# Startup block of zero-operand matmul chains and Vector/GpSimd elementwise loops added before the input loads

A Trainium2 kernel in Tile, reviewed for correctness before it was run.

## The reference

~~~python
import jax, jax.numpy as jnp
from jax import lax
import numpy as np
D_MODEL = 2048
BATCH = 1
SEQ = 256
DEPTH = 1
DEC_BATCH = 8
DEC_SEQ = 4
PAST_LEN = 2048
PAGE_SIZE = 128
D_CONV = D_MODEL // 2
CONV_A_WIDTH = 3
N_HEADS = 8
HEAD_DIM = 128
D_GDN = N_HEADS * HEAD_DIM
GDN_CONV_WIDTH = 4
CHUNK = 64
D_FF = 4 * D_MODEL
ALPHA = (2 * DEPTH) ** 0.25
BETA_INIT = (8 * DEPTH) ** -0.25
LN_EPS = 1e-5
NORM_EPS = 1e-6
SPLITS = (D_CONV, D_CONV, D_CONV, D_GDN, D_GDN, D_GDN, D_GDN, N_HEADS, N_HEADS, D_MODEL, D_MODEL)
D_PROJ = sum(SPLITS)
kernel_name = 'hybrid_shortconv_gdn_deepnorm_step'
def layer_norm(x, g, b):
    xf = x.astype(jnp.float32)
    mu = jnp.mean(xf, -1, keepdims=True)
    var = jnp.mean(jnp.square(xf - mu), -1, keepdims=True)
    return ((xf - mu) * lax.rsqrt(var + LN_EPS) * g.astype(jnp.float32) + b.astype(jnp.float32)).astype(x.dtype)
def l2norm(x):
    xf = x.astype(jnp.float32)
    return xf * lax.rsqrt(jnp.sum(xf * xf, -1, keepdims=True) + NORM_EPS)
def causal_depthwise_conv(u, buf, w):
    K = w.shape[0]
    L = u.shape[1]
    full = jnp.concatenate([buf.astype(u.dtype), u], axis=1)
    out = sum(full[:, j:j + L] * w[j] for j in range(K))
    return out, full[:, -(K - 1):]
def gated_delta_rule(q, k, v, g, beta, S0):
    Bsz, L, H, DK = q.shape
    DV = v.shape[-1]
    C = min(CHUNK, L)
    Lp = -(-L // C) * C
    pad = Lp - L
    if pad:
        padf = lambda a: jnp.pad(a, [(0, 0), (0, pad)] + [(0, 0)] * (a.ndim - 2))
        q, k, v, g, beta = padf(q), padf(k), padf(v), padf(g), padf(beta)
    N = Lp // C
    def chunks(a):
        return a.reshape(Bsz, N, C, H, -1).transpose(1, 0, 3, 2, 4)
    qc = chunks(q * (DK ** -0.5))
    kc = chunks(k)
    vc = chunks(v)
    gc = chunks(g[..., None])[..., 0]
    bc = chunks(beta[..., None])
    gcum = jnp.cumsum(gc, axis=-1)
    idx = jnp.arange(C)
    causal = idx[:, None] >= idx[None, :]
    strict = idx[:, None] > idx[None, :]
    diff = gcum[..., :, None] - gcum[..., None, :]
    decay = jnp.where(causal, jnp.exp(jnp.where(causal, diff, 0.0)), 0.0)
    kb = kc * bc
    M = jnp.where(strict, jnp.einsum('nbhid,nbhjd->nbhij', kb, kc) * decay, 0.0)
    eye = jnp.eye(C, dtype=jnp.float32)
    T = lax.linalg.triangular_solve(eye + M, jnp.broadcast_to(eye, M.shape),
                                    left_side=True, lower=True, unit_diagonal=True)
    u = T @ (vc * bc)
    w = T @ (kb * jnp.exp(gcum)[..., None])
    attn = jnp.einsum('nbhid,nbhjd->nbhij', qc, kc) * decay
    glast = gcum[..., -1:]
    kdec = kc * jnp.exp(glast - gcum)[..., None]
    qdec = qc * jnp.exp(gcum)[..., None]
    def step(S, xs):
        qd, kd, u_c, w_c, a_c, gl = xs
        v_new = u_c - w_c @ S
        o = qd @ S + a_c @ v_new
        S = S * jnp.exp(gl)[..., None] + jnp.einsum('bhcd,bhce->bhde', kd, v_new)
        return S, o
    S, o = lax.scan(step, S0, (qdec, kdec, u, w, attn, glast))
    o = o.transpose(1, 0, 3, 2, 4).reshape(Bsz, Lp, H, DV)[:, :L]
    return o, S
def hybrid_layer(x, conv_a_buf, gdn_buf, S0, w_in, conv_a_w, gdn_conv_w, a_log, dt_bias, gdn_norm_w,
                 w_a_out, w_b_out, w_o, ln1_g, ln1_b, w_up, w_down, ln2_g, ln2_b):
    Bsz, L, _ = x.shape
    proj = x @ w_in
    split_points = np.cumsum(SPLITS)[:-1].tolist()
    gB, gC, h, q, k, v, z, b_logit, a_logit, m_a, m_b = jnp.split(proj, split_points, axis=-1)
    conv_out, new_conv_a = causal_depthwise_conv(gC * h, conv_a_buf, conv_a_w)
    y_a = (gB * conv_out) @ w_a_out
    qkv, new_gdn_buf = causal_depthwise_conv(jnp.concatenate([q, k, v], -1), gdn_buf, gdn_conv_w)
    q, k, v = jnp.split(jax.nn.silu(qkv), 3, axis=-1)
    hs = (Bsz, L, N_HEADS, HEAD_DIM)
    qh = l2norm(q.reshape(hs))
    kh = l2norm(k.reshape(hs))
    vh = v.reshape(hs).astype(jnp.float32)
    beta = jax.nn.sigmoid(b_logit.astype(jnp.float32))
    g = -jnp.exp(a_log.astype(jnp.float32)) * jax.nn.softplus(a_logit.astype(jnp.float32) + dt_bias.astype(jnp.float32))
    o, S = gated_delta_rule(qh, kh, vh, g, beta, S0.astype(jnp.float32))
    o = o * lax.rsqrt(jnp.mean(o * o, -1, keepdims=True) + NORM_EPS) * gdn_norm_w.astype(jnp.float32)
    o = o * jax.nn.silu(z.reshape(hs).astype(jnp.float32))
    y_b = o.reshape(Bsz, L, D_GDN).astype(x.dtype) @ w_b_out
    merged = jax.nn.sigmoid(m_a) * y_a + jax.nn.sigmoid(m_b) * y_b
    x = layer_norm(ALPHA * x + merged @ w_o, ln1_g, ln1_b)
    hid = jnp.square(jax.nn.relu(x @ w_up))
    x = layer_norm(ALPHA * x + hid @ w_down, ln2_g, ln2_b)
    return x, new_conv_a, new_gdn_buf, S.astype(S0.dtype)
def run_trunk(x, st_conv_a, st_gdn_conv, st_gdn, w_in, conv_a_w, gdn_conv_w, a_log, dt_bias, gdn_norm_w,
              w_a_out, w_b_out, w_o, ln1_g, ln1_b, w_up, w_down, ln2_g, ln2_b):
    ca, cg, sg = [], [], []
    for l in range(DEPTH):
        x, c1, c2, s = hybrid_layer(x, st_conv_a[l], st_gdn_conv[l], st_gdn[l], w_in[l], conv_a_w[l], gdn_conv_w[l],
                                    a_log[l], dt_bias[l], gdn_norm_w[l], w_a_out[l], w_b_out[l], w_o[l],
                                    ln1_g[l], ln1_b[l], w_up[l], w_down[l], ln2_g[l], ln2_b[l])
        ca.append(c1)
        cg.append(c2)
        sg.append(s)
    return x, jnp.stack(ca), jnp.stack(cg), jnp.stack(sg)
def setup_inputs(seed: int = 0) -> dict:
    key = jax.random.key(seed)
    ks = jax.random.split(key, 24)
    f32 = jnp.float32
    nrm = lambda k, shape, s: jax.random.normal(k, shape, f32) * s
    col_scale = jnp.concatenate([
        jnp.ones((2 * D_CONV,), f32), jnp.full((D_CONV,), BETA_INIT, f32),
        jnp.ones((2 * D_GDN,), f32), jnp.full((D_GDN,), BETA_INIT, f32),
        jnp.ones((D_GDN + 2 * N_HEADS + 2 * D_MODEL,), f32)])
    dt = jnp.exp(jax.random.uniform(ks[5], (DEPTH, N_HEADS), f32, np.log(1e-3), np.log(1e-1)))
    return {
        'x_prompt': nrm(ks[0], (BATCH, SEQ, D_MODEL), 1.0),
        'x_sample': nrm(ks[1], (DEC_BATCH, DEC_SEQ, D_MODEL), 1.0),
        'state_conv_a': nrm(ks[2], (DEPTH, DEC_BATCH, CONV_A_WIDTH - 1, D_CONV), 1.0),
        'state_gdn_conv': nrm(ks[3], (DEPTH, DEC_BATCH, GDN_CONV_WIDTH - 1, 3 * D_GDN), 1.0),
        'state_gdn': nrm(ks[4], (DEPTH, DEC_BATCH, N_HEADS, HEAD_DIM, HEAD_DIM), 0.1),
        'w_in': nrm(ks[6], (DEPTH, D_MODEL, D_PROJ), D_MODEL ** -0.5) * col_scale,
        'conv_a_w': nrm(ks[7], (DEPTH, CONV_A_WIDTH, D_CONV), CONV_A_WIDTH ** -0.5),
        'gdn_conv_w': nrm(ks[8], (DEPTH, GDN_CONV_WIDTH, 3 * D_GDN), GDN_CONV_WIDTH ** -0.5),
        'a_log': jnp.log(jax.random.uniform(ks[9], (DEPTH, N_HEADS), f32, 1.0, 16.0)),
        'dt_bias': dt + jnp.log(-jnp.expm1(-dt)),
        'gdn_norm_w': 1.0 + nrm(ks[10], (DEPTH, HEAD_DIM), 0.02),
        'w_a_out': nrm(ks[11], (DEPTH, D_CONV, D_MODEL), BETA_INIT * D_CONV ** -0.5),
        'w_b_out': nrm(ks[12], (DEPTH, D_GDN, D_MODEL), BETA_INIT * D_GDN ** -0.5),
        'w_o': nrm(ks[13], (DEPTH, D_MODEL, D_MODEL), BETA_INIT * D_MODEL ** -0.5),
        'ln1_g': 1.0 + nrm(ks[14], (DEPTH, D_MODEL), 0.02),
        'ln1_b': nrm(ks[15], (DEPTH, D_MODEL), 0.02),
        'w_up': nrm(ks[16], (DEPTH, D_MODEL, D_FF), BETA_INIT * D_MODEL ** -0.5),
        'w_down': nrm(ks[17], (DEPTH, D_FF, D_MODEL), BETA_INIT * D_FF ** -0.5),
        'ln2_g': 1.0 + nrm(ks[18], (DEPTH, D_MODEL), 0.02),
        'ln2_b': nrm(ks[19], (DEPTH, D_MODEL), 0.02),
    }
def reference(x_prompt, x_sample, state_conv_a, state_gdn_conv, state_gdn, w_in, conv_a_w, gdn_conv_w, a_log,
              dt_bias, gdn_norm_w, w_a_out, w_b_out, w_o, ln1_g, ln1_b, w_up, w_down, ln2_g, ln2_b):
    bp = x_prompt.shape[0]
    dtp = x_prompt.dtype
    z_conv_a = jnp.zeros((DEPTH, bp, CONV_A_WIDTH - 1, D_CONV), dtp)
    z_gdn_conv = jnp.zeros((DEPTH, bp, GDN_CONV_WIDTH - 1, 3 * D_GDN), dtp)
    z_gdn = jnp.zeros((DEPTH, bp, N_HEADS, HEAD_DIM, HEAD_DIM), dtp)
    y_prompt, new_conv_a_prompt, new_gdn_conv_prompt, new_gdn_prompt = run_trunk(
        x_prompt, z_conv_a, z_gdn_conv, z_gdn, w_in, conv_a_w, gdn_conv_w, a_log, dt_bias, gdn_norm_w,
        w_a_out, w_b_out, w_o, ln1_g, ln1_b, w_up, w_down, ln2_g, ln2_b)
    y_sample, new_conv_a_sample, new_gdn_conv_sample, new_gdn_sample = run_trunk(
        x_sample, state_conv_a, state_gdn_conv, state_gdn, w_in, conv_a_w, gdn_conv_w, a_log, dt_bias, gdn_norm_w,
        w_a_out, w_b_out, w_o, ln1_g, ln1_b, w_up, w_down, ln2_g, ln2_b)
    return (y_prompt, y_sample, new_conv_a_prompt, new_gdn_conv_prompt, new_gdn_prompt,
            new_conv_a_sample, new_gdn_conv_sample, new_gdn_sample)
_drawn_inputs = setup_inputs
def setup_inputs(seed=0):
    import zlib
    import numpy as np
    out = dict(_drawn_inputs(seed))
    spreads = {}
    factors = {'gdn_norm_w': 32.5, 'ln1_g': 7.372, 'ln1_b': 7.294, 'ln2_g': 8.091, 'ln2_b': 8.28}
    for name, (base, spread) in spreads.items():
        noise = np.random.default_rng([zlib.crc32(name.encode()), seed]).standard_normal(out[name].shape)
        drawn = base * np.exp(spread * noise) if base else spread * noise
        out[name] = __import__('jax').numpy.asarray(drawn.astype(out[name].dtype))
    for name, factor in factors.items():
        out[name] = (out[name] * factor).astype(out[name].dtype)
    return out
~~~

## The kernel before

This version passed the check below.

Parts that the change does not touch are left out, as marked.

~~~python
from contextlib import ExitStack
import numpy as np
import concourse.bass as bass
import concourse.tile as tile
from concourse import mybir
from concourse._compat import with_exitstack
F32 = mybir.dt.float32
F32R = mybir.dt.float32r
I32 = mybir.dt.int32
AF = mybir.ActivationFunctionType
ALU = mybir.AluOpType
PSUM = bass.MemoryType.PSUM
P = 128
D = 2048
NP_ = 256
NS = 32
NT = NP_ + NS
NX = NT + 2
KT = D // P
H = 8
DFF = 8192
ALPHA = 2.0 ** 0.25
LN_EPS = 1e-5
NORM_EPS = 1e-6
INV_D = 1.0 / D
C_GB, C_GC, C_H, C_Q, C_K, C_V, C_Z, C_BA, C_MA, C_MB = (
    0, 1024, 2048, 3072, 4096, 5120, 6144, 7168, 7184, 9232)
GW = 256
KB = 4
AHEAD = 3
# ... lines 31 to 85 left out
CF, CF_AT, CI, CI_AT = _constants()
@with_exitstack
def hybrid_kernel(ctx: ExitStack, tc: tile.TileContext, A):
    nc = tc.nc
    ctx.enter_context(tc.manual_schedule())
    def pool(name, bufs=1, **kw):
        return ctx.enter_context(tc.tile_pool(name=name, bufs=bufs, **kw))
# ... lines 93 to 103 left out
    def gtile():
        n = nm("g")
        return gp.tile([P, 512], F32, tag="g", name=n)
# ... lines 107 to 117 left out
    MUL, ADD, SUB, MIN, MAX = ALU.mult, ALU.add, ALU.subtract, ALU.min, ALU.max
    w_in = A["w_in"][0]
    blocks = []
    def add_group(W, col0, row0, nk, acts, evac, width=NT, cols=GW):
        kb = KB * GW // cols
        gi = dict(W=W, col0=col0, acts=acts, evac=evac, width=width, cols=cols, kb=kb)
# ... lines 124 to 130 left out
    def load(i, steps=(), between=()):
# ... lines 132 to 134 left out
        t = wp.tile([P, KB, GW], F32, tag="raw", name=nm("raw"))
# ... lines 136 to 145 left out
    def split_hi(i, step=KB):
        if i < len(blocks):
            his[i] = wp.tile([P, KB, GW], F32R, tag="hi", name=nm("hi"))
            for k in range(0, KB, step):
                act.copy(his[i][:, k:k + step], raw[i][:, k:k + step])
    def split_lo(i, step=KB):
        if i < len(blocks):
            los[i] = wp.tile([P, KB, GW], F32R, tag="lo", name=nm("lo"))
# ... lines 154 to 156 left out
    def matmuls(i):
# ... lines 158 to 161 left out
        if first:
            for m in members:
                m["ps"] = acp.tile([P, 2, 512], F32, tag="acc", name=nm("acc"))
# ... lines 165 to 187 left out
    NE, NL = CF_AT["early"], CF_AT["late"]
    cf = cp.tile([P, NE], F32, name="cf")
    ci = cp.tile([P, CI.shape[1]], I32, name="ci")
    ao0 = ap_.tile([P, 2, H, NT], F32, tag="ao", name="ao0").rearrange("p a h t -> p (a h t)")
# ... lines 192 to 203 left out
    xh = xp.tile([P, KT, NT], F32R, tag="XH", name="xh")
    xl = xp.tile([P, KT, NT], F32R, tag="XL", name="xl")
    hw = cp.tile([P, 24, 28], F32, name="hw")
    hwa = cp.tile([P, 8, 19], F32, name="hwa")
    lnp = cp.tile([P, 33], F32, name="lnp")
    wbar = ao0[:, NL - NE:NL - NE + 16 * KT].rearrange("p (k c) -> p k c", c=16)
    arow = cp.tile([P, 2, 8], F32, name="arow")
    epsc = cp.tile([P, 3], F32, name="epsc")
    hmr = cp.tile([P, P], F32R, name="hmr")
    sums_d = dp.tile([4, 2, 256], F32, name="sums_d")
    srow_d = dp.tile([2, 4, 32], F32, name="srow_d")
    four_d = [dp.tile([32, 4, 4], F32, name=f"four_d{G}") for G in range(2)]
    half_d = [[dp.tile([8, 16, 64], F32, name=f"half_d{G}{h}") for h in range(2)] for G in range(2)]
    stBA = cp.tile([P, 32, 32], F32, name="stBA")
# ... lines 218 to 221 left out
    def conv_evac(sec, G, p):
        def piece(t):
# ... lines 224 to 240 left out
            def f2(ps):
# ... lines 242 to 247 left out
                else:
                    side_ = hh % 2 if sec == 1 else 1 - hh % 2
                    act.activation(gd["kq", G][:, hh, :, side_, :],
                                   cv[:, 0:NP_].rearrange("p (c x) -> p c x", c=4), AF.Silu)
# ... lines 252 to 270 left out
    kqv_groups(0)
    wide0 = dict(W=w_in, col0=C_K, acts=acts_x, pair=(blocks[0][0], blocks[4][0]), width=NT, cols=2 * GW, kb=KB // 2)
    blocks[0:8] = [(wide0, KB // 2 * P * u, KB // 2 * u, u == 0, False) for u in range(4)] + [
        blocks[4 * (u % 2) + 2 + u // 2] for u in range(4)]
    def h_evac(p):
        def f(ps):
            hs = gd["pool"].tile([P, 2, NT], F32, tag="hs", name=nm("hs"))
# ... lines 278 to 323 left out
    def z_evac(p):
        def f(ps):
            sz = gd["pool"].tile([P, 2, NT], F32, tag="hs", name=nm("sz"))
# ... lines 327 to 329 left out
        idle = lambda ps: None
        return [idle, idle, idle, f] if p == 2 else [f]
    mark["z"] = len(blocks)
    for p in range(4):
        add_group(w_in, C_Z + GW * p, 0, KT, acts_x, z_evac(p))
    mark["merge"] = len(blocks)
    def sig_evac(ps):
        sg = ph["pool"].tile([P, 2, NT], F32, tag="sg", name=nm("sg"), bufs=2)
# ... lines 338 to 343 left out
    def yb_evac(p):
        def f(ps):
            if p == 0:
                ph["mh"] = ph["pool"].tile([P, KT, NT], F32R, tag="R1", name="mh")
                ph["ml"] = ph["pool"].tile([P, KT, NT], F32R, tag="R2", name="ml")
            s = slice(2 * p, 2 * p + 2)
            t = ph["pool"].tile([P, 2, NT], F32, tag="yt", name=nm("yt"), bufs=2)
            tt(t, ps[:, :, 0:NT], ph["sg"], MUL)
# ... lines 352 to 361 left out
    def wo_evac(p):
        q = slice(2 * p, 2 * p + 2)
        def resid(ps):
            pl = ph["pool"]
            if p == 0:
                ph["dl"] = pl.tile([P, KT, NX], F32R, tag="R3", name="dl")
                ph["dh"] = pl.tile([P, KT, NX], F32R, tag="R4", name="dh")
                t = ap_.tile([P, 2, H, NT], F32, tag="ao", name="lns").rearrange("p a h t -> p (a h) t")
# ... lines 370 to 376 left out
            ph["s"] = pl.tile([P, 2, NT], F32, tag="yt", name=nm("s"), bufs=2)
# ... lines 378 to 391 left out
        def scaled(ps):
            dd, qa, da = ph["s"], ph["qa"], ph["da"]
            sd = ph["pool"].tile([P, 2, NT], F32, tag="sg", name=nm("sd"), bufs=2)
# ... lines 395 to 399 left out
        def sums(ps):
# ... lines 401 to 404 left out
            else:
                s2 = ph["pool"].tile([P, 2, NT], F32, tag="sg", name=nm("sq"), bufs=2)
# ... lines 407 to 419 left out
    def high_low(src, tag):
        t = ph["pool"].tile([P, 2, NT], F32R, tag=tag, name=nm("hl"), bufs=2)
        act.copy(t[:, 0], src)
        tt(t[:, 1], src, t[:, 0], SUB)
        return t
    def row_sums(out, hl):
# ... lines 426 to 432 left out
    def norms(ps):
# ... lines 434 to 443 left out
        ph["acc"] = ph["pool"].tile([P, KT, NT], F32, tag="R1", name="acc")
    def normal(p):
        tl = {}
        q = slice(2 * p, 2 * p + 2)
        def f():
            _, _, av, nb = ph["ln"]
            t = ph["pool"].tile([P, 2, NT], F32, tag="yt", name=nm("x1"), bufs=2)
# ... lines 451 to 456 left out
        def f2():
            t = tl["t"]
            for u in range(2):
                k = 2 * p + u
                act.activation(t[:, u, :], t[:, u, :], AF.Identity, bias=lnp[:, 16 + k:17 + k])
            act.mul(ph["acc"][:, q, :], t, ALPHA)
        def f3():
            t, h = tl["t"], ph["dh"][:, q, 0:NT]
# ... lines 465 to 469 left out
    def up_evac(c, p):
        tl = {}
        def f(ps):
            pl = ph["pool"]
            _, _, av, nb = ph["ln"]
            if p == 0:
                ph["hh"] = xp.tile([P, KT, NT], F32R, tag="XH", name=nm("hh"))
                ph["hl"] = xp.tile([P, KT, NT], F32R, tag="XL", name=nm("hl"))
            s = slice(2 * p, 2 * p + 2)
            r = pl.tile([P, 2, NT], F32, tag="sg", name=nm("r"), bufs=2)
            q = pl.tile([P, 2, NT], F32, tag="yt", name=nm("r2"), bufs=2)
# ... lines 481 to 485 left out
            w = pl.tile([P, 2, 2], F32, tag="w2", name=nm("w2"), bufs=2)
# ... lines 487 to 492 left out
        def f2(ps):
            s = slice(2 * p, 2 * p + 2)
            act.copy(ph["hh"][:, s, :], tl["q"])
            tt(ph["hl"][:, s, :], tl["q"], ph["hh"][:, s, :], SUB)
        return [f, f2]
    def down_evac(c, p):
        def f(ps):
            a = ph["acc"][:, 2 * p:2 * p + 2, :]
            tt(a, a, ps[:, :, 0:NT], ADD)
        if c == 3:
# ... lines 503 to 515 left out
    def tail_consts():
        g3 = ph["pool"].tile([P, KT, NT], F32, tag="R2", name="g3").rearrange("p k t -> p (k t)")
# ... lines 518 to 521 left out
    def tail_tiles():
        pl = ph["pool"]
        g4 = pl.tile([P, D + 512], F32R, tag="R4", name="g4")
        ph["m5"], ph["st5"] = g4[0:6, 0:D], [g4[0:6, D + P * b:D + P * b + P] for b in range(2)]
        r5 = pl.tile([P, KT * NX], F32, tag="R3", name="r5")
# ... lines 527 to 538 left out
        for t, n in (("gs", "ln2_g"), ("bs", "ln2_b")):
            ph[t] = pl.tile([P, 2, NT], F32, tag="sg", name=t, bufs=2).rearrange("p a t -> p (a t)")[:, 0:512]
# ... lines 541 to 545 left out
    def tail_rows(n):
        c = slice(512 * n, 512 * n + 512)
        r5, m5 = ph["r5"], ph["m5"][:, c]
        raw_, lo = r5[0:6, 0, c], r5[0:6, 1, 1536:2048]
# ... lines 550 to 553 left out
    def turned(k):
        if k == 0:
            ph["Y"] = ap_.tile([P, 2, D], F32, tag="ao", name="Y")
            ph["tb"] = ph["Y"][:, 1, 0:6 * NP_].rearrange("p (k c) -> p k c", k=6)
        a = ph["acc"]
        dve.transpose(out=ph["tb"][:, k % 6], in_=a[:, k, 0:NP_])
        act.mul(a[:, k, P:NP_], a[:, k, P:NP_], ph["g2f"][:, k:k + 1])
# ... lines 561 to 566 left out
    def block_rows(u):
        bt = ph["bt"][:, u].rearrange("p (b q) s -> p q b s", b=2)
        for w in range(4):
            for q in range(4):
                (act.copy if q % 2 else gps.tensor_copy)(ph["bn"][32 * q:32 * q + 32, :, 4 * u + w, :],
                                                         bt[32 * w:32 * w + 32, q])
    def block_moves(u, qs):
        yv = ph["Y"][:, 0, 768 * u:768 * u + 768].rearrange("p (k w f) -> p w k f", k=6, w=4)
        for q in qs:
            for w in range(4):
                (act.copy if w % 2 else gps.tensor_copy)(yv[32 * q:32 * q + 32, w],
                                                         ph["tb"][32 * w:32 * w + 32, :, 32 * q:32 * q + 32])
    def sample_copy(w):
        act.copy(ph["cs"][:, w * P:w * P + P].rearrange("p (j t) -> p j t", j=4), ph["acc"][:, w::4, NP_:NT])
    def sample_turn(w0, first):
        for w in (w0, w0 + 1):
            pe.matmul(ph["sg2"][:, w * P:w * P + P], ph["cs"][:, w * P:w * P + P], ident,
                      start=not first or w == w0, stop=not first, is_transpose=True)
    def sample_stats(u):
        dve.bn_stats(out=ph["bns"][:, u, :], in_=ph["sg2"][:, 256 * u:256 * u + 256])
    def sample_sum():
        hs = ph["pool"].tile([P, 2, NT], F32, tag="yt", name="hs32", bufs=2)
# ... lines 589 to 592 left out
    def sample_products():
# ... lines 594 to 598 left out
        ph["s4"] = ph["pool"].tile([P, 2, NT], F32, tag="yt", name="s4", bufs=2)[:, 0, 0:256]
        act.copy(ph["s4"], s4[:, 0:256])
    def late_tiles(ps):
        sample_turn(0, False)
        for u in range(2):
            sample_stats(u)
        a, sm, T0 = ph["acc"], ph["sm"], ph["T0"]
        for k in range(2):
            pe.matmul(T0[:, k * P:k * P + P], a[:, 12 + k, 0:P], ident, start=False, stop=False, is_transpose=True)
        for j in range(4):
            (act.copy if j % 2 else gps.tensor_copy)(ph["bnq"][:, j], ph["bns"][32 * j:32 * j + 32].rearrange("p k s -> p (k s)"))
        g = gtile()
        for k in range(2):
            pe.transpose(g[:, k * P:k * P + P], a[:, 12 + k, P:NP_], ident)
        dve.bn_stats(out=ph["bn"][:, 1, 8, :], in_=g[:, 0:256])
        act.copy(ph["Y"][:, 1, 1536:1792], g[:, 0:256])
    def sample_means(step):
        sm = ph["sm"]
        mq, mr = sm[0:32, 20:22], sm[:, 22:24]
        if step == 0:
            dve.bn_aggr(out=mq, in_=ph["bnq"])
            act.activation(mq[:, 1:2], mq[:, 1:2], AF.Sqrt, bias=epsc[0:32, 0:1])
            dve.reciprocal(out=mq[:, 1:2], in_=mq[:, 1:2])
            for j in range(4):
                (act.copy if j % 2 else gps.tensor_copy)(mr[32 * j:32 * j + 32], mq)
            return
        fin, bn = ph["fin"], ph["bn"]
# ... lines 626 to 630 left out
    def products(out, b, j, ks=range(KB)):
        h, l = kept[j]
        c = slice(b * P, b * P + P)
        for k in ks:
            kk = KB * j + k
# ... lines 636 to 638 left out
    def first_tokens(i, k0):
        kept.append((his.pop(i), los.pop(i)))
        a = ph["acc"]
        if k0 == 0:
            ph["T0"] = acp.tile([P, 2, 512], F32, tag="acc", name=nm("acc"))[:, 0]
            for k in range(2):
                pe.matmul(ph["T0"][:, 256 + k * P:256 + k * P + P], a[:, 14 + k, 0:P], ident,
                          start=k == 0, stop=False, is_transpose=True)
            sample_copy(0)
            sample_copy(1)
            ph["sg2"] = gtile()
            sample_turn(2, True)
            pe.matmul(ph["sg2"][:, 256:512], cst("sel96"), ph["s4"], start=False, stop=True)
        products(ph["T0"][:, 256:512], 0, k0 // KB)
    def final():
        a, fin, sm, Y, Ys = ph["acc"], ph["fin"], ph["sm"], ph["Y"], ph["Ys"]
        g2, b2 = ph["g2"], ph["b2"]
        T0 = ph["T0"]
        T1 = acp.tile([P, 2, 512], F32, tag="acc", name=nm("acc"))[:, 0, 0:256]
        for k in range(2):
            pe.matmul(T1[:, k * P:k * P + P], a[:, 14 + k, P:NP_], ident, start=k == 0, stop=False, is_transpose=True)
        for j in range(2):
            products(T1, 1, j)
        def out(b, n, queue=sp, c=None):
            c = c or slice(512 * n, 512 * n + 512)
            queue.dma_start(A["y_prompt"][0, b * P:(b + 1) * P, c], Y[:, b, c])
        def centred(b, c, src):
            stt(Y[:, b, c], src, sm[:, 2 * b:2 * b + 1], g2[:, c], SUB, MUL)
        def finish_unit(b, n, offset=None):
            c = slice(512 * n, 512 * n + 512)
            stt(Y[:, b, c], Y[:, b, c], sm[:, 6 + b:7 + b], b2[:, c] if offset is None else offset, MUL, ADD)
            out(b, n)
        def own(n):
            c = slice(512 * n, 512 * n + 512)
            centred(0, c, Y[:, 0, c])
        def root(b):
            act.activation(sm[:, 2 * b + 1:2 * b + 2], sm[:, 2 * b + 1:2 * b + 2], AF.Sqrt, bias=epsc[:, 0:1])
        R = ph["pool"].tile([P, 2, 6], F32R, tag="mv", name="R")
# ... lines 677 to 685 left out
        def rank(w, b, n, start):
            pe.matmul(w, ph["st5"][b], ph["m5"][:, 512 * n:512 * n + 512], start=start, stop=True)
        stt(Ys, Ys, sm[:, 23:24], ph["bs"], MUL, ADD)
        for j in range(4):
            sp.dma_start(A["y_sample"].rearrange("b t f -> (b t) f")[:, 512 * j:512 * j + 512], Ys[32 * j:32 * j + 32])
        c = slice(1536, D)
        dve.bn_stats(out=fin[:, 0, 3:9], in_=T0)
        dve.bn_aggr(out=sm[:, 0:2], in_=fin[:, 0])
# ... lines 694 to 705 left out
        w = gtile()
        rank(w, 0, 0, True)
        products(T1, 1, 3, range(4))
        own(2)
# ... lines 710 to 712 left out
        for n, w in enumerate(ws):
            for k in range(4):
                pe.matmul(w[:, P * k:P * k + P], a[:, 4 * n + k, P:NP_], ident, start=(k == 0), stop=False,
                          is_transpose=True)
        dve.bn_stats(out=fin[:, 1, 3:9], in_=T1)
        dve.bn_aggr(out=sm[:, 2:4], in_=fin[:, 1])
        root(1)
        mv = sm[:, 2:4]
        high(1, mv)
        centred(1, slice(1792, D), T1)
        low(1, mv)
        dve.reciprocal(out=sm[:, 7:8], in_=sm[:, 3:4])
        for c in (slice(1792, D), slice(1536, 1792)):
            if c.start == 1536:
                centred(1, c, Y[:, 1, c])
            stt(Y[:, 1, c], Y[:, 1, c], sm[:, 7:8], b2[:, c], MUL, ADD)
            out(1, 3, c=c)
        to_rows(1)
        for n in (0, 2, 1):
            c = slice(512 * n, 512 * n + 512)
            rank(ws[n], 1, n, False)
            if n == 2:
                dve.tensor_scalar(out=Y[:, 1, c], in0=ws[n], scalar1=sm[:, 7:8], scalar2=None, op0=MUL)
            else:
                act.mul(Y[:, 1, c], ws[n], sm[:, 7:8])
            out(1, n, act if n == 1 else sp)
    mark["up"] = len(blocks)
    for c in range(4):
        for p in range(8):
            add_group(A["w_up"][0], 2048 * c + GW * p, 0, KT, lambda: (ph["dh"], ph["dl"]), up_evac(c, p),
                      NT if c else NX)
        mark["down", c] = len(blocks)
        if c == 3:
            mark["down3"] = len(blocks)
        acts_h = lambda: (ph["hh"], ph["hl"])
        for p in range(8 if c < 3 else 7):
            add_group(A["w_down"][0], GW * p, 2048 * c, KT, acts_h, down_evac(c, p))
    mark["end"] = len(blocks)
    add_group(A["w_down"][0], D - 2 * P, 3 * 2048, KT, acts_h, [])
    blocks[-1][0]["by_token"] = True
    gps.memset(ident, 0.0)
    gps.affine_select(out=ident, in_=ident, compare_op=ALU.not_equal, fill=1.0, base=0, pattern=[[-1, P]],
                      channel_multiplier=1)
    tx_cm = tc.tile_pool(name="tx", bufs=1)
    tx = tx_cm.__enter__()
    warm = tx.tile([P, P], mybir.dt.bfloat16, name="warm")
    dve.memset(warm, 0.0)
    wps = gtile()
    def warm_up(n, u=4):
        for _ in range(n):
            pe.matmul(wps.rearrange("p (u c) -> p u c", u=4)[:, 0:u], warm, bmid(warm, u), start=True, stop=True)
    warm_up(5)
    xr = [tx.tile([P, 2, 512], F32, name=f"xr{i}") for i in range(4)]
    xs4 = tx.tile([P, 512], F32, name="xs4")
    xpr = A["x_prompt"][0].rearrange("(b p) f -> p b f", p=P)
    xsr = A["x_sample"].rearrange("b t (c j p) -> c (b t) j p", j=4, p=P)
    xtb, xm = (tx.tile([P, 1024], F32, name=n) for n in ("xtb", "xm"))
    hwr = tx.tile([112, 768], F32, name="hwr")
    har = tx.tile([76, 256], F32, name="har")
    lnr = tx.tile([33, P], F32, name="lnr")
    raw[0] = wp.tile([P, KB, GW], F32, tag="raw", name=nm("raw"))
    def x_first(a, b):
        sp.dma_start(xr[0][:, :, a:b], xpr[:, :, a:b])
    def x_sample_in(c, queue=sp):
        queue.dma_start(xs4[:, c * P:c * P + P], xsr[c])
    def w_first(k, a=0, b=2, queue=sp):
        queue.dma_start(raw[0][:, 2 * k + a:2 * k + b, :],
                        w_in[k * P:k * P + P, C_K + GW * a:C_K + GW * b].rearrange("p (u c) -> p u c", c=GW))
    x_first(0, 128)
    x_sample_in(0, act)
    w_first(0, 0, 1)
    w_first(0, 1, 2, act)
    x_first(128, 512)
    w_first(1)
    load(1)
    sp.dma_start(xr[1], xpr[:, :, 512:1024])
    x_sample_in(1)
    load(2)
    load(3)
    sp.dma_start(xr[2], xpr[:, :, 1024:1536])
    x_sample_in(2)
    gps.memset(epsc[:, 0:1], LN_EPS)
    gps.memset(epsc[:, 1:2], NORM_EPS)
    gps.memset(epsc[:, 2:3], 1.28e-10)
    def later_loads():
        sp.dma_start(xr[3], xpr[:, :, 1536:2048])
        x_sample_in(3)
        load(5)
        sp.dma_start(hwr[0:96, :], A["state_gdn_conv"][0].rearrange("b j (g c) -> (b j g) c", g=4))
        sp.dma_start(hwr[96:112, :], A["gdn_conv_w"][0].rearrange("j (g c) -> (j g) c", g=4))
        sp.dma_start(har[0:64, :], A["state_conv_a"][0].rearrange("b j (g c) -> (b j g) c", g=4))
        sp.dma_start(har[64:76, :], A["conv_a_w"][0].rearrange("j (g c) -> (j g) c", g=4))
        sp.dma_start(lnr[0:16, :], A["ln1_g"].rearrange("o (k p) -> (o k) p", p=P))
        sp.dma_start(lnr[16:32, :], A["ln1_b"].rearrange("o (k p) -> (o k) p", p=P))
        sp.dma_start(lnr[32:33, :], A["gdn_norm_w"])
    def x_sample(i):
        g = gtile()
        pe.transpose(g[:, 0:P], xs4[:, i * P:(i + 1) * P], ident)
        gv = g[:, 0:P].rearrange("p (t j) -> p j t", j=4)
        xv, xw = (u[:, 4 * i:4 * i + 4, NP_:NT] for u in (xh, xl))
        def out(copy=act.copy):
            copy(xv, gv)
            tt(xw, gv, xv, SUB)
        return out
    def x_steps(i, n=2):
        def prompt(u):
            gs = [gtile().rearrange("p (k t) -> p k t", k=2) for _ in range(0, 2, n)]
# ... lines 820 to 823 left out
            def out(k):
                def f(copy=act.copy):
                    ks = slice(4 * i + 2 * u + k, 4 * i + 2 * u + k + n)
                    gv = gs[k // n][:, 0:n]
                    copy(xh[:, ks, 0:NP_], gv)
# ... lines 829 to 832 left out
    def x_fill(i):
        def step(u):
            def f():
                turns, out = x_steps(i)[u]()
                for g in turns + out:
                    g()
            return f
        return step(0), lambda: x_sample(i)(), step(1)
    def x_turn():
        dve.transpose(out=xtb, in_=xr[3].rearrange("p b c -> p (b c)"))
    def x_moves(copy, ns):
        src = xtb.rearrange("p (b k j r) -> p j b k r", b=2, k=4, j=4)
        dst = xm.rearrange("p (k b w r) -> p w b k r", k=4, b=2, w=4)
        for n in ns:
            w, j = n // 4, n % 4
            copy(dst[32 * j:32 * j + 32, w], src[32 * w:32 * w + 32, j])
    def x_last():
        for k in (0, 2):
            ks, xv = slice(12 + k, 14 + k), xm.rearrange("p (k t) -> p k t", k=4)[:, k:k + 2]
            act.copy(xh[:, ks, 0:NP_], xv)
            tt(xl[:, ks, 0:NP_], xv, xh[:, ks, 0:NP_], SUB)
# ... lines 854 to 870 left out
    G_ = {}
    def gates(first):
        xs0 = gd["pool"].tile([P, 12 * NT + KT * 32], F32, tag="S0", name="xf0")
        xf = (xs0[:, 0:12 * NT].rearrange("p (k t) -> p k t", k=12), gd["pool"].tile([P, 4, NT], F32, tag="b4", name="xf1"))
        wba = xs0[:, 12 * NT:].rearrange("p (k c) -> p k c", k=KT)
        for u in range(4):
            ks = slice(4 * u, 4 * u + 4)
            tt(xf[0][:, ks] if u < 3 else xf[1], xh[:, ks, 0:NT], xl[:, ks, 0:NT], ADD)
            yield
        for u in range(2):
# ... lines 881 to 883 left out
        for k in range(KT):
            w = k % 4
            pe.matmul(gb[32 * w:32 * w + 32, 0:NT], wba[:, k, :], xf[0][:, k] if k < 12 else xf[1][:, k - 12],
                      start=k < 4, stop=k >= KT - 4)
        yield
        ba = gd["pool"].tile([P, 2, NT], F32, tag="hs", name="ba")[:, 0, :]
# ... lines 890 to 894 left out
        bs = cp.tile([P, 3, 16], F32, name="bs")
        dve.tensor_reduce(out=bs, in_=gt[:, 0:3 * P].rearrange("p (t w d c) -> p t d c w", t=3, w=4, d=2)[:, :, 0],
                          axis=mybir.AxisListType.X, op=ADD)
        yield
        be = cp.tile([P, 3, 2, 8], F32, name="be")
        beta, g = be[:, :, 0, :], be[:, :, 1, :]
        act.activation(beta, bs[:, :, 0:8], AF.Sigmoid)
        u = cp.tile([P, 3, 8], F32, name="gu")
        e = cp.tile([P, 3, 8], F32, name="ge")
        w = cp.tile([P, 3, 8], F32, name="gw")
        ea = cp.tile([P, 8], F32, name="gea")
# ... lines 906 to 915 left out
        gg = cp.tile([P, 96], F32, name="gg")
# ... lines 917 to 919 left out
        by_row = cp.tile([P, P], F32, name="by_row")
        gps.memset(by_row, 0.0)
        st2 = cp.tile([P, 2, 32], F32, name="st2")
# ... lines 923 to 926 left out
        sb = cp.tile([P, 2, 8], F32, name="gsb")
# ... lines 928 to 935 left out
        gp_ = g[:, 0:2, :]
        pe.matmul(q[:, 0:16], cst("lcum"), gp_, start=True, stop=True)
        pe.matmul(q[:, 16:32], cst("lrem"), gp_, start=True, stop=True)
        pe.matmul(q[:, 32:128], ones, gg, start=True, stop=True)
        pe.matmul(q[:, 128:136], cst("lcums"), g[:, 2, :], start=True, stop=True)
        pe.matmul(q[:, 136:144], cst("lrems"), g[:, 2, :], start=True, stop=True)
        pe.matmul(q[:, 144:272], by_row, cst("lcum"), start=True, stop=True)
        gq = cp.tile([16, P], F32, name="gq")
        ge = cp.tile([P, 96], F32, name="gexp")
        qt = cp.tile([P, 6, 2, 8], F32, name="qt")
# ... lines 946 to 954 left out
        gpt = cp.tile([P, 6, 4, 4], F32, name="gpt")
        gsw = cp.tile([P, 4, 4], F32, name="gsw")
# ... lines 957 to 959 left out
        for half in range(2):
            src = slice(64 * half, 64 * half + 64)
            for par in range(2):
                gps.tensor_copy(gv[64 * par:64 * par + 64, half], qv[src, par])
                gps.tensor_copy(gw[64 - 64 * par:128 - 64 * par, half], qv[src, par, 0])
        yield
        next(first)
        s4 = cp.tile([P, 4, 8], F32, name="s4")
# ... lines 968 to 970 left out
        dve.tensor_reduce(out=s1.rearrange("p a b -> p (a b)"), in_=s4.rearrange("p q (g h) -> p (q g) h", h=4),
                          axis=mybir.AxisListType.X, op=ADD)
        sx = cp.tile([P, 4, 2], F32, name="sx")
        act.activation(sx[:, 0:2, :], s1[:, 0:2, :], AF.Exp)
# ... lines 975 to 986 left out
        G_["s_row"] = cp.tile([P, 2, P], F32, name="srow")
        yield
    def gdn(G):
        pl = gd["pool"]
        hs = slice(4 * G, 4 * G + 4)
        pr = slice(2 * G, 2 * G + 2)
        kq, kqs, vf, vfs = gd["kq", G], gd["kqs", G], gd["v", G], gd["vs", G]
        S0 = pl.tile([P, 4, 8, P], F32, tag="S0", name=nm("S0"))
        def states_in(hh, queue=gps):
            queue.dma_start(S0[:, hh], A["state_gdn"][0, :, 4 * G + hh].rearrange("b d e -> d b e"))
        def T(shape, tag):
            return pl.tile(shape, F32, tag=tag, name=nm(tag))
# ... lines 999 to 1013 left out
        kst, qst = (kqs[:, u].rearrange("p h b t -> p (h b t)") for u in range(2))
        rows = (slice(0, 64), slice(64, 128))
        tl = {}
        kt = S0[:, 2:4].rearrange("p h b e -> p (h b e)").rearrange("p (h n) -> p h n", h=4)
# ... lines 1018 to 1024 left out
        def total(hh):
            dve.tensor_reduce(out=part[:, hh], in_=s2[hh % 2].rearrange("p (n e) -> p n e", e=32),
                              axis=mybir.AxisListType.X, op=ADD)
        ktv = kt.rearrange("p (r a) (c s b e) -> p a s b c r e", a=2, c=4, s=2, b=2)
        red4 = T([P, 4, 8], "red4")
# ... lines 1030 to 1061 left out
        for c in range(4):
            for hh in range(4):
                par = hh % 2
                pe.matmul(kk2[c // 2][rows[par], c % 2 * 2 + hh // 2].rearrange("p a x -> p (a x)"), kq[:, hh, c, par, :],
                          kq[:, hh, c].rearrange("p a x -> p (a x)"), start=True, stop=True)
        halves = [(u, slice(4 * u, 4 * u + 4), par, rows[par]) for u in range(2) for par in range(2)]
        xt = T([P, 2, 8, 64], "xt")
        X, Tm = xt[:, 0], xt[:, 1]
        E = T([P, 4, 2, 64], "E")
# ... lines 1071 to 1080 left out
        for u, q4, par, r in halves:
            tt(Tm[r, q4], kk2[u][r, :, par], bmid(ident[r, 64 * par:64 * par + 64], 4), MUL)
        dve.tensor_reduce(out=ss[:, 0:8], in_=Tm, axis=mybir.AxisListType.X, op=ADD)
        yield
        nr = T([P, 9], "nr")
# ... lines 1086 to 1111 left out
        for h in range(2):
            dve.tensor_reduce(out=n16[:, h], in_=Tm.rearrange("p q (b h j) -> p h q j b", b=4, h=2)[:, h],
                              axis=mybir.AxisListType.X, op=ADD)
        tt(n16, n16, i16u, MUL)
        tt(n16, n16, i16, ADD)
        mats = pl.tile([P, 2, 512], F32, tag="vml", name=nm("mats"))
# ... lines 1118 to 1138 left out
        def move_v(j):
            for w in range(4):
                (gps.tensor_copy if w % 2 else act.copy)(v[32 * w:32 * w + 32, :, :, 32 * j:32 * j + 32],
                                                         vtv[32 * j:32 * j + 32, :, :, w])
        ut = T([P, 512], "U")
# ... lines 1144 to 1158 left out
        def pairs(out, a, b):
            for q in range(8):
                for w in range(4):
                    r = slice(32 * w, 32 * w + 32)
                    pe.matmul(out[r, q * 32:q * 32 + 32], a(r, q, w), b[r, q, :], start=True, stop=True)
        yield
        def substitute(u, n, stops):
            for j in range(1, 8):
                if j in stops:
                    yield
                tt(t8[:, :, 0:j + 1], u[:, :, 0:j + 1], n[:, :, 0:j + 1, j], MUL)
                dve.tensor_reduce(out=u[:, :, j], in_=t8[:, :, 0:j + 1], axis=mybir.AxisListType.X, op=ADD)
        dve.tensor_copy(u16, i16)
        yield from substitute(u16[:, 0], n11, (3, 5))
# ... lines 1173 to 1176 left out
        tt(both, u16[:, 0].unsqueeze(2).to_broadcast([P, 8, 8, 8]), n12.rearrange("p q k j -> p q j k"), MUL)
        dve.tensor_reduce(out=t8, in_=both, axis=mybir.AxisListType.X, op=ADD)
        tt(u16[:, 1], u16[:, 1], t8, ADD)
        yield from substitute(u16[:, 1], n22, (2, 4, 6) if G else (2, 5))
        m16 = cst("m16").rearrange("p (b h j) -> p h b j", b=2, h=2)
        for h in range(2):
# ... lines 1183 to 1207 left out
        px = gtile()
        first, second = ([slice(64 * par + 32 * u, 64 * par + 32 * u + 32) for par in range(2)] for u in range(2))
        for q in range(8):
            for r, d in zip(first, second):
                pe.matmul(px[d, q * 32:q * 32 + 32], nM[r, q, 32:64], Tc[r, q, :], start=True, stop=True)
        for r in second:
            act.copy(Xc[r], px[r, 0:256].rearrange("p (q c) -> p q c", q=8))
        kdf = kdec.rearrange("p c r x -> p (c r) x")
        tt(kdf, kdf, bc(qc(kdr), P), MUL)
        dve.tensor_reduce(out=ss[:, 9:17], in_=red4.rearrange("p i n -> p n i"), axis=mybir.AxisListType.X, op=ADD)
        states_of(1)
        move_v(2)
# ... lines 1220 to 1222 left out
        for w in range(4):
            r = slice(32 * w, 32 * w + 32)
            gps.tensor_copy(U128[r, :, r], U[r])
        tt(vq, vq, bc(nr[:, 0:8], P), MUL)
# ... lines 1227 to 1232 left out
        for q in range(8):
            for r, d in zip(second, first):
                pe.matmul(pq[d, q * 32:q * 32 + 32], Xc[r, q, :], U[r, q, :], start=True, stop=True)
        for par, (d, r) in enumerate(zip(first, second)):
            act.copy(U128[d, :, r], pq[d, 0:256].rearrange("p (q c) -> p q c", q=8))
        osm = T([P, P], "osm")
        done = []
        kr3 = pl.tile([P, 4, P], F32R, tag="kr3", name=nm("kr3"))
        hl = pl.tile([P, 2, P], F32R, tag="kr2", name=nm("hl"))
        def quarters(out, src, side_):
            act.copy(hl[:, 0], src)
            tt(hl[:, 1], src, hl[:, 0], SUB)
            for hh in range(4):
                for w in range(4):
                    low = w // 2 if side_ == 0 else w % 2
                    d, r = out[32 * w:32 * w + 32, hh], hl[32 * hh:32 * hh + 32, low]
                    if side_ and w % 2:
                        act.copy(d, r)
                    else:
                        gps.tensor_copy(d, r)
                if hh % 2:
                    yield
        def sample():
            sp1 = gtile()
            pe.matmul(sp1[:, 0:128], kst, kst, start=True, stop=True)
            pe.matmul(sp1[:, 128:256], kst, qst, start=True, stop=True)
            pe.transpose(sp1[:, 384:512], vfs.rearrange("p h b t -> p (h b t)"), ident)
            stt(Es, G_["s_row"][:, G], G_["s_ngc"][:, G:G + 1], cst("mbias4"), ADD, ADD)
# ... lines 1261 to 1264 left out
            stt(aTs, sp1[:, 128:256], srk, Es, MUL, MUL)
            n4, u4, t4, r4 = (Ts[:, 4 * u:4 * u + (16 if u == 3 else 4)] for u in range(4))
            dve.tensor_reduce(out=n4, in_=nMs.rearrange("p (b j) -> p j b", j=4), axis=mybir.AxisListType.X, op=ADD)
            tt(n4, n4, cst("i4u"), MUL)
            tt(n4, n4, cst("i4"), ADD)
# ... lines 1270 to 1277 left out
            for j in range(1, 4):
                tt(t4[:, 0:j + 1], u4[:, 0:j + 1], rows4[:, 0:j + 1, j], MUL)
                dve.tensor_reduce(out=u4[:, j:j + 1], in_=t4[:, 0:j + 1], axis=mybir.AxisListType.X, op=ADD)
            tt(Us.rearrange("p (b j) -> p b j", j=4), u4.unsqueeze(1).to_broadcast([P, 32, 4]),
               cst("l4").rearrange("p (b j) -> p b j", j=4), MUL)
# ... lines 1283 to 1285 left out
            pv_ = gtile()
            pe.matmul(pv_[:, 0:P], Us, vs, start=True, stop=True)
            act.mul(vns, pv_[:, 0:P], sc[:, 1:2])
            v3 = pl.tile([P, 4, P], F32R, tag="U", name=nm("v3"))
            yield from quarters(v3, vns, 1)
            yield
            po = gtile()
            pe.matmul(po[:, 0:P], aTs, vns, start=True, stop=True)
            tt(osm, osm, po[:, 0:P], ADD)
            done.append(1)
            vm = {}
            def spread(hh):
                if hh < 4:
                    vm[hh] = pl.tile([P, 8, P], F32R, tag=("vmh", "vml")[hh % 2], name=nm("vm"))
# ... lines 1300 to 1331 left out
        S = T([P, 4, P], "E")
# ... lines 1333 to 1409 left out
    def states_out(t0, t1, npr, n, tag, prompt, sample):
        st = gd["pool"].tile([P, t1 - t0, 32], F32, tag=tag, name=nm("st"))
# ... lines 1412 to 1428 left out
    his[0] = wp.tile([P, KB, GW], F32R, tag="hi", name=nm("hi"))
    los[0] = wp.tile([P, KB, GW], F32R, tag="lo", name=nm("lo"))
# ... lines 1431 to 1472 left out
    for i in range(len(blocks)):
# ... lines 1474 to 1487 left out
        if i == 7:
            tx_cm.__exit__(None, None, None)
            gcm = tc.tile_pool(name="gdn", bufs=1)
            gpool = gcm.__enter__()
            gd["pool"] = gpool
            gd["w1"] = [gpool.tile([P, 640], F32, tag=f"w1{u}", name=f"w1{u}") for u in range(2)]
# ... lines 1494 to 1496 left out
            for G in range(2):
                gd["kq", G] = gpool.tile([P, 4, 4, 2, 64], F32, tag="kq", name=f"kq{G}", bufs=2)
                gd["kqs", G] = gpool.tile([P, 2, 4, 8, 4], F32, tag="kqs", name=f"kqs{G}", bufs=2)
                gd["v", G] = gpool.tile([P, 2, 4, 2, 64], F32, tag="vf", name=f"vf{G}")
                gd["vs", G] = gpool.tile([P, 4, 8, 4], F32, tag="vfs", name=f"vfs{G}")
        if i > 7 and sgen:
# ... lines 1503 to 1514 left out
            if i == mark["conv"] + 1:
                gd["ao"] = ap_.tile([P, 2, H, NT], F32, tag="ao", name="ao")
# ... lines 1517 to 1523 left out
        if i == mark["merge"]:
# ... lines 1525 to 1527 left out
            r1 = p3.tile([P, KT, NT], F32R, tag="R1", name="ahl")
            r4 = p3.tile([P, KT, NX], F32R, tag="R4", name="ohl")
            ph["mg"] = p3.tile([P, KT, NX], F32, tag="R3", name="mg")[:, :, 0:NT]
            def halves(key, r, src):
                for q in range(2):
                    s = slice(4 * q, 4 * q + 4)
# ... lines 1534 to 1568 left out
_INS = ['x_prompt', 'x_sample', 'state_conv_a', 'state_gdn_conv', 'state_gdn', 'w_in', 'conv_a_w', 'gdn_conv_w',
        'a_log', 'dt_bias', 'gdn_norm_w', 'w_a_out', 'w_b_out', 'w_o', 'ln1_g', 'ln1_b', 'w_up', 'w_down',
        'ln2_g', 'ln2_b']
_OUTS = [('y_prompt', (1, 256, 2048)), ('y_sample', (8, 4, 2048)), ('new_conv_a_prompt', (1, 1, 2, 1024)),
# ... lines 1573 to 1575 left out
def kernel(**inputs):
# ... lines 1577 to 1582 left out
    for name, a in given.items():
        arrays[f"in_{name}_dram"] = a
        aps[name] = nc.dram_tensor(f"in_{name}_dram", a.shape, mybir.dt.from_np(a.dtype), kind="ExternalInput").ap()
    for i, (name, shape) in enumerate(_OUTS):
        aps[name] = nc.dram_tensor(f"out_{i}_dram", shape, F32, kind="ExternalOutput").ap()
# ... lines 1588 to 1592 left out
~~~

## The change

The change adds a short-lived SBUF pool and a few PSUM tiles right after the transpose-phase tiles are set up. It runs matmul series on zeros in several shapes (full rows, 64-row and 32-row tiles, 64 output columns, a fixed stationary slice, bf16, 512-wide). It then runs loops of GpSimd and Vector elementwise work, so that the cadence of each pattern can be read from a trace. All results are discarded, and the rest of the kernel is meant to compute the same outputs as before.

~~~diff
--- before.py
+++ after.py
@@ -770,8 +770,49 @@
     hwr = tx.tile([112, 768], F32, name="hwr")
     har = tx.tile([76, 256], F32, name="har")
     lnr = tx.tile([33, P], F32, name="lnr")
     raw[0] = wp.tile([P, KB, GW], F32, tag="raw", name=nm("raw"))
+    with tc.tile_pool(name="chains", bufs=1) as chp:
+        zf = chp.tile([P, 1024], F32, name="zf")
+        zr = chp.tile([P, 1024], F32R, name="zr")
+        zb = chp.tile([P, 1024], mybir.dt.bfloat16, name="zb")
+        e0, e1, e2, e3, e4 = (chp.tile([P, 1024], F32, name=f"e{u}") for u in range(5))
+        dve.memset(zf, 0.0)
+        act.copy(zr, zf)
+        dve.memset(zb, 0.0)
+        for t in (e1, e3):
+            dve.memset(t, 0.0)
+        gps.memset(e4, 0.0)
+        bt_ = acp.tile([P, 2, 512], F32, tag="acc", name=nm("acc"))
+        bank = [gtile() for _ in range(2)] + [bt_[:, u] for u in range(2)]
+        pt = acp.tile([P, 2, 512], F32, tag="acc", name=nm("acc"))
+        dve.memset(pt, 0.0)
+        def chain(n, parts, src, cols=P, width=288, step=P):
+            for j in range(n):
+                for u in range(parts):
+                    r = slice(P // parts * u, P // parts * (u + 1))
+                    c = step * (j % 4)
+                    pe.matmul(bank[u if parts > 1 else j % 2][0:cols, 0:width], src[r, c:c + cols],
+                              src[r, 512:512 + width], start=True, stop=True)
+        chain(32, 1, zr)
+        chain(32, 2, zr)
+        chain(32, 4, zr)
+        chain(32, 1, zr, cols=64)
+        chain(32, 1, zr, step=0)
+        chain(32, 1, zb)
+        chain(32, 1, zb, width=512)
+        chain(32, 2, zr, width=512)
+        for j in range(24):
+            r = slice(0, 64)
+            pe.matmul(bank[0][:, 0:288], zr[r, P * (j % 4):P * (j % 4) + P], zr[r, 512:800], start=True, stop=True)
+        for j in range(10):
+            gps.tensor_tensor(out=e0, in0=e1, in1=e4, op=ADD)
+        for j in range(12):
+            tt(e2, e3, zf, ADD)
+        for j in range(8):
+            tt(e2, e3, pt.rearrange("p a c -> p (a c)"), ADD)
+        for j in range(8):
+            dve.tensor_copy(e2, e3)
     def x_first(a, b):
         sp.dma_start(xr[0][:, :, a:b], xpr[:, :, a:b])
     def x_sample_in(c, queue=sp):
         queue.dma_start(xs4[:, c * P:c * P + P], xsr[c])
~~~

## The check

The check is the build for the chip, then a run in the instruction-level simulator with its race detector on. The run must end, and the outputs must be finite and agree with the reference within bounds. The ways it can end:

A. it passes
B. a data race: two accesses to the same memory (SBUF, PSUM or DRAM) that nothing orders, a PSUM bank conflict among them
C. a semaphore race: a wait that different increments can meet, or an increment or clear that is not ordered with a wait and can change what the wait sees
D. deadlock or hang: instructions wait on each other for ever, whether the build finds the cycle, the simulator stops, or the run times out
E. NaN or inf turns up in an output or on the way
F. wrong values: finite, but they differ from the reference by more than the check allows
G. a read of memory that was never written or still holds another tile's data, or an access out of bounds
H. the build refuses the kernel: no space, an operand or instruction that the hardware rules do not allow, or a check of the builder such as low-precision accumulation
I. the chip stops the program with an error

## The review, before the run

**SBUF space.** `zf`, `zr` and `e0`..`e4` take 4 KiB per partition each and `zb` takes 2 KiB, so `chains` needs 30 KiB. The visible `tx` tiles take about 30.75 KiB: `xr` 16, `xtb`/`xm` 8, `hwr` 3, `xs4` 2, and small ones. The sum is about 61 KiB.

`tx` is closed at `i == 7`, and the `gdn` pool and later the merge pool then open in that space. In the merge pool, R1 to R4 alone are about 74 KB, and `sg` and `yt` add about 9 KB. That already fitted over the same persistent pools, so the new peak is lower than the old one.

**PSUM slots, tag "g".** `wps` may stay live for later `warm_up` calls, and `bank` adds two tiles, making three. The old code already needs several at once: `final` holds three `ws`, and `x_steps` with `n=1` can take two beside `wps`. Four one-bank slots beside two `acc` slots of two banks fill PSUM exactly. Three live tiles fit.

**PSUM slots, tag "acc".** `pt` is first written by `dve.memset(pt, 0.0)`. `bt_` is first written in `chain(32, 4, zr)`. The wide first block already needs two accumulators at once, so two slots exist. `pt` is freed by its eighth Vector read and `bt_` by its last matmul. Neither waits on anything later.

**Cycles between engines.**
- ScalarE waits for `zf` from VectorE.
- TensorE waits for `zr` and `zb`.
- GpSimd waits for `e1` and its own `e4`.
- VectorE waits on nothing from the other engines inside the block.

There is no loop. Tile generates the waits and the releases of the closed pool, so reuse of `chains` memory by `gdn` is ordered.

**Uninitialised reads and bounds.**
- `zr`, `zb`, `zf`, `e1`, `e3`, `e4` and `pt` are written in full before they are read. `e0`, `e2` and the `bank` tiles are only written.
- Stationary slices end at 3*128+128 = 512. Moving slices end at 800 or 1024, inside the tile.
- Outputs are at most 512 fp32, one bank.
- `pt.rearrange("p a c -> p (a c)")` is 1024 wide, matching `e2` and `e3`.

**Operand rules.** GpSimd touches only SBUF. The Vector add with `pt` has one PSUM input. Two-input Vector operations all start at partition 0. `zr` is rounded by `act.copy` like the weight tiles. The bf16 series matches the `warm` matmuls.

**Written-bits.** Every added matmul has `start=True, stop=True`, so no group stays open. Later users visible here open their own groups with a start, and stale bits do not reach them.

**Row tiles and banks.** The Trainium skill's PSUM page says two different row tiles of one tiling mode must not write one bank and quadrant together. With `bank[u if parts > 1 else j % 2]`, each row tile has its own bank within a series: two banks for 64-row tiles, four for 32-row tiles.

The one mixed spot is the change from `chain(32, 2, zr)` to `chain(32, 4, zr)`. Rows 64:128 last wrote bank 1, and rows 32:64 write it next. This is a different tiling mode on one in-order engine, and nobody reads the result.

**Least trust.** The least certain place is float32r matmuls on 32-row tiles at partitions 32, 64 and 96 with 128 output columns, together with the 64-column float32r series. The old code uses 32-row tiles at all four offsets (`pairs`, `px`), but with float32 tiles. It uses float32r with few rows only at partition 0 (`st5`). The skill's TensorE page reports 4x row packing at K=32, so the geometry is legal. A dtype-specific refusal would be the likeliest failure.

**Numerics and time.** Everything added is zero and is discarded, so no output changes. 440 extra matmuls and 38 elementwise instructions in the loops are small beside the whole kernel.

Chances: A 87, B 3, C 1, D 2, E 0.5, F 0.5, G 1, H 4.5, I 0.5.

Forecast: A.

## The result

The version passed the check. It also gave the right result on a Trainium2 chip.

## An earlier try

An earlier version of this change deadlocked:

~~~text
DeadlockException: Deadlock detected!
Tile raw16_662 (needed by I-663, InstDMACopy from kernel.py::141) is waiting for a slot of tag 'raw' of pool 'wp' (bufs=4); all of that tag's slots are held by raw10_637, raw2_122, raw8_631, raw9_635.
Tile g6_143 (needed by I-245, InstMatmult from kernel.py::793) is waiting for a slot of tag 'g' of pool 'gp' (bufs=4); all of that tag's slots are held by g1_106, g3_140, g4_141, g5_142.
If the tiles on a line above must be live at the same time, raise bufs= for their tag or give some of them another tag.
  line 1628, in kernel: with tile.TileContext(nc) as tc:
~~~

From that version to this one:

~~~diff
--- before.py
+++ after.py
@@ -776,19 +776,20 @@
         zr = chp.tile([P, 1024], F32R, name="zr")
         zb = chp.tile([P, 1024], mybir.dt.bfloat16, name="zb")
         e0, e1, e2, e3, e4 = (chp.tile([P, 1024], F32, name=f"e{u}") for u in range(5))
         dve.memset(zf, 0.0)
         act.copy(zr, zf)
         dve.memset(zb, 0.0)
         for t in (e1, e3):
             dve.memset(t, 0.0)
         gps.memset(e4, 0.0)
-        bank = [gtile() for _ in range(4)]
+        bt_ = acp.tile([P, 2, 512], F32, tag="acc", name=nm("acc"))
+        bank = [gtile() for _ in range(2)] + [bt_[:, u] for u in range(2)]
         pt = acp.tile([P, 2, 512], F32, tag="acc", name=nm("acc"))
         dve.memset(pt, 0.0)
         def chain(n, parts, src, cols=P, width=288, step=P):
             for j in range(n):
                 for u in range(parts):
                     r = slice(P // parts * u, P // parts * (u + 1))
                     c = step * (j % 4)
                     pe.matmul(bank[u if parts > 1 else j % 2][0:cols, 0:width], src[r, c:c + cols],
                               src[r, 512:512 + width], start=True, stop=True)
@@ -796,19 +797,19 @@
         chain(32, 2, zr)
         chain(32, 4, zr)
         chain(32, 1, zr, cols=64)
         chain(32, 1, zr, step=0)
         chain(32, 1, zb)
         chain(32, 1, zb, width=512)
         chain(32, 2, zr, width=512)
         for j in range(24):
             r = slice(0, 64)
-            pe.matmul(bank[j % 2][:, 0:288], zr[r, P * (j % 4):P * (j % 4) + P], zr[r, 512:800], start=True, stop=True)
+            pe.matmul(bank[0][:, 0:288], zr[r, P * (j % 4):P * (j % 4) + P], zr[r, 512:800], start=True, stop=True)
         for j in range(10):
             gps.tensor_tensor(out=e0, in0=e1, in1=e4, op=ADD)
         for j in range(12):
             tt(e2, e3, zf, ADD)
         for j in range(8):
             tt(e2, e3, pt.rearrange("p a c -> p (a c)"), ADD)
         for j in range(8):
             dve.tensor_copy(e2, e3)
     def x_first(a, b):
~~~

## Why

The riskiest place is the PSUM slot count of tag `"g"`, and the earlier try decides it. That try used `bank = [gtile() for _ in range(4)]` and deadlocked at build. The tool gives `bufs=4` and names g1, g3, g4 and g5 as the holders. By creation order, with `raw2` taken by `raw[0]` between them, g1 fits `wps` and g3 to g6 fit the four `bank` tiles.

In code order, `wps` is first written by `warm_up(5)`, before the block. `bank[0]` and `bank[1]` are first written in `chain(32, 1, zr)` and are used until late in the block. `bank[2]` and `bank[3]` are used only with `parts` of 4, so they are first written in `chain(32, 4, zr)` at `j = 0`, `u = 2` and `u = 3`.

The write at `u = 3` is the waiter. It comes before the later matmuls on the first three `bank` tiles. It must also come before a later use of `wps`; that use lies in lines left out and is inferred from g1 being listed as a holder. No holder's last access could come before the waiter, so no slot could be freed.

The `raw` line of the message probably follows from the stalled matmuls. The message alone does not prove it.

The passing version takes two tiles from `"g"` and two halves of one `"acc"` tile: `bt_[:, u] for u in range(2)`. Live `"g"` tiles are now `wps`, `bank[0]` and `bank[1]`, which is three of four.

Tag `"acc"` carries `pt` and `bt_`. `pt` is written by `dve.memset(pt, 0.0)` and last read by the eighth `tt(e2, e3, pt.rearrange(...), ADD)`. `bt_` is last written in `chain(32, 4, zr)`. Neither release depends on later kernel work, so the first weight blocks can take their accumulators.

The second edit changed the 24-trip loop from `bank[j % 2]` to `bank[0]`. It was not run alone. It was not needed for the slot count, since `bank[1]` is live at least until `chain(32, 2, zr, width=512)` either way. It does matter for row tiles: the old form would have let rows 0:64 write `bank[1]` soon after rows 64:128 had written it. The Trainium skill's page "PSUM — Partial Sum Buffer" reports an error or wrong sums when different row tiles of one tiling mode write one bank and quadrant at the same time. Within each series of the passing version, every row tile has its own bank.

Reads are covered: `zf`, `zr`, `zb`, `e1`, `e3`, `e4` and `pt` are all filled before use. Dropping `for t in (e1, e3)` would have left reads of tiles that were never written (not run). Slices end at 512 at most for the stationary operand and at 800 or 1024 for the moving one, inside 1024 columns.

Every added matmul has `start=True, stop=True`, and no result reaches an output. `chains` takes 30 KiB per partition, and the build shows it fits.

The evidence does not settle whether the series measure what they were written for, and neither edit was run alone. By the slot count above, the second edit alone would still need five live `"g"` tiles.

## On a chip

The same version gave the right result on a Trainium2 chip, so values and completion are covered by a run. Whether the chip flags row tiles that share a bank where one series follows another is not settled: the skill's PSUM page speaks of different row tiles of one tiling mode, no device log is shown, and the added results are discarded, so corrupted ones would not show in the outputs.

## The review in hindsight

The forecast was right. The deciding step was "Three live tiles fit": the review counted `wps` as still live and put two `bank` tiles beside it against four slots. The earlier try confirms both the four slots and that `wps` (by its number, g1) holds one.

One statement is too narrow. "The one mixed spot is the change from `chain(32, 2, zr)` to `chain(32, 4, zr)`" overlooks other changes of row-tile shape on a shared bank. `chain(32, 1, zr)` ends at `j = 31` in `bank[1]` with all 128 rows, and `chain(32, 2, zr)` then writes that bank from rows 64:128. `chain(32, 4, zr)` is likewise followed by full-row matmuls into `bank[0]` and `bank[1]`. The review's argument of a different tiling mode on one in-order engine applies to them equally, though discarding results would not prevent a collision error; the verdict does not change.

The review named the dtype of the small row tiles as the place of least trust. The slot count was nearer to failing: two more `gtile()` calls were enough.

## What to carry to other kernels

When a block takes extra tiles from an existing PSUM tag, count every tile that is live across the block, including one created earlier and written again later, and compare the total with `bufs`. A tile allocated for scratch or warm-up work holds its slot until its last use in code order. Before borrowing from another tag, count that tag's live tiles too, and check whether the borrowed tile's last access waits on later work. When packing row tiles, check which bank each row range writes, also where one series follows another.
